# A change to a kernel

A Trainium2 kernel in raw Bass for eight cores. Each change is traced through the code before it is run; then its result is given, and at the end why.

## The inputs

From the reference program:

~~~python
D_MODEL = 2048
BATCH = 4
SEQ = 2048
DEPTH = 1
GRID_W = 64
CTX_LEN = 256
HEAD_DIM = 128
N_Q_HEADS = 12
N_KV_HEADS = 4
Q_PER_KV = N_Q_HEADS // N_KV_HEADS
N_FOURIER_GROUPS = 4
FOURIER_GROUP_DIM = 128
ATTN_WIDTH = N_Q_HEADS * HEAD_DIM
KV_WIDTH = N_KV_HEADS * HEAD_DIM
FOURIER_WIDTH = N_FOURIER_GROUPS * FOURIER_GROUP_DIM
IN_WIDTH = ATTN_WIDTH + 2 * KV_WIDTH + FOURIER_WIDTH
MIX_WIDTH = ATTN_WIDTH + FOURIER_WIDTH
D_FF = 4 * D_MODEL
Q_BLOCK = 128
ROPE_THETA = 10000.0
ROPE_AXIS_DIM = HEAD_DIM // 2
N_MOD = 6
EPS = 1e-6
kernel_name = "hybrid_gqa_fourier_dit_prefix_layer"
def setup_inputs(seed: int = 0) -> dict:
    key = jax.random.key(seed)
    ks = jax.random.split(key, 16)
    f32 = jnp.float32
    n = lambda k, shape, s: jax.random.normal(k, shape, f32) * s
    return {
        "x": n(ks[0], (BATCH, SEQ, D_MODEL), 1.0),
        "c": n(ks[1], (BATCH, D_MODEL), 1.0),
        "ctx": n(ks[2], (BATCH, CTX_LEN, D_MODEL), 1.0),
        "c_ctx": n(ks[3], (D_MODEL,), 1.0),
        "w_ada": n(ks[4], (DEPTH, D_MODEL, N_MOD * D_MODEL), D_MODEL ** -0.5),
        "b_ada": n(ks[5], (DEPTH, N_MOD * D_MODEL), 0.02),
        "norm1_g": 1.0 + n(ks[6], (DEPTH, D_MODEL), 0.02),
        "w_in": n(ks[7], (DEPTH, D_MODEL, IN_WIDTH), D_MODEL ** -0.5),
        "q_norm_g": 1.0 + n(ks[8], (DEPTH, HEAD_DIM), 0.02),
        "k_norm_g": 1.0 + n(ks[9], (DEPTH, HEAD_DIM), 0.02),
        "w_fourier": n(ks[10], (DEPTH, N_FOURIER_GROUPS, FOURIER_GROUP_DIM, FOURIER_GROUP_DIM), FOURIER_GROUP_DIM ** -0.5),
        "w_out": n(ks[11], (DEPTH, MIX_WIDTH, D_MODEL), MIX_WIDTH ** -0.5),
        "norm2_g": 1.0 + n(ks[12], (DEPTH, D_MODEL), 0.02),
        "w_mlp1": n(ks[13], (DEPTH, D_MODEL, D_FF), D_MODEL ** -0.5),
        "w_mlp2": n(ks[14], (DEPTH, D_FF, D_MODEL), D_FF ** -0.5),
        "final_norm_g": 1.0 + n(ks[15], (D_MODEL,), 0.02),
    }
~~~

## The kernel

This version passes the check below. Parts that the changes do not touch are left out, as marked.

~~~python
import numpy as np
from contextlib import ExitStack
import concourse.bass as bass
import concourse.mybir as mybir
from concourse.bass_utils import run_bass_kernel_spmd
F32 = mybir.dt.float32
BF16 = mybir.dt.bfloat16
ALU = mybir.AluOpType
AF = mybir.ActivationFunctionType
AX = mybir.AxisListType
D = 2048
SEQ = 2048
BATCH = 4
CTX = 256
NOWN = 1024
HD = 128
NQH = 12
NKV = 4
DFF = 8192
EPS = 1e-6
NKEY = 2304
KB = 1024
ARENA_BYTES = 207 * KB + 768
SCALE = float(HD) ** -0.5
GH = NQH // NKV
NT = 18
NB = 16
NPAIR = 9
NUNIT = 32
NSTEP = NUNIT * NPAIR
NQK = 42
QKU = [(t, 3) for t in range(NT)] + [(t, cb) for cb in range(3) for t in range(8)]
ADAORD = (2, 3, 5)
NADA = 73
def rope_no(u):
    return u if u < 16 else u - 2
def pool_adds(u):
    return u + 1 if u < 16 else 16 if u < 18 else u - 1
def ada_ticks():
    out = []
    for m in ADAORD:
        out += [('mm', m, kc) for kc in range(16)] + [('row', m, 0)]
        if m == 3:
            out += [('sel', m, 0)]
        else:
            for jb in range(4):
                out += [('bc', m, jb), ('add', m, jb)]
            out += [('nil', m, 0)]
    return out
def four_ticks():
    out = [('w', n, g, 0) for n in range(2) for g in range(4)]
    for hq in range(2):
        for g in range(4):
            out += [('f', hq, g, c) for c in range(4)] + [('x', hq, g, 0)] + [('s', hq, g, c) for c in range(4)]
            out += [('o', hq, g, 0), ('o', hq, g, 1)]
    return out
# ... lines 57 to 105 left out
def build_program():
    nc = bass.Bass("TRN2", target_bir_lowering=False)
    def din(name, shape, dt=F32):
        return nc.dram_tensor(name, list(shape), dt, kind="ExternalInput").ap()
# ... lines 110 to 118 left out
    w_in = din("w_in", [D, 3072])
# ... lines 120 to 134 left out
    out_d = nc.dram_tensor("out", [NOWN, D], F32, kind="ExternalOutput").ap()
    with ExitStack() as st:
        arena = st.enter_context(nc.sbuf_tensor("arena", [128, ARENA_BYTES // 4], F32))
        psum = st.enter_context(nc.psum_tensor("psum", [128, 4096], F32))
        def AV(off, nbytes, dt=F32):
            off, nbytes = int(off), int(nbytes)
            assert off % 4 == 0 and nbytes % 4 == 0 and off + nbytes <= ARENA_BYTES, (off, nbytes)
            a = arena[:, off // 4:(off + nbytes) // 4]
            if dt == BF16:
                a = a.bitcast(BF16)
            return a
        def PS(bank):
            return psum[:, bank * 512:(bank + 1) * 512]
        def PSB(bank):
            return psum[:, bank * 512:(bank + 1) * 512].bitcast(BF16)
# ... lines 150 to 155 left out
        STP = AV(o, 1024, BF16).rearrange("p (k m) -> p k m", k=16); o += 1024
# ... lines 157 to 165 left out
        WB = [AV(base, 16 * KB, BF16).rearrange("p (k n) -> p k n", k=16), AV(base + 16 * KB, 16 * KB, BF16).rearrange("p (k n) -> p k n", k=16)]
# ... lines 167 to 169 left out
        VW = 130
# ... lines 171 to 176 left out
        PQ = AV(P0, 8 * KB, BF16).rearrange("p (v c n) -> p v c n", v=2, c=4)
        hT = AV(H0, 72 * KB, BF16).rearrange("p (t k n) -> p t k n", t=NT, k=16)
        XT = [AV(QT0 + i * 8 * KB, 8 * KB) for i in range(4)]
        XN = [AV(o_, 4 * KB, BF16) for o_ in (QT0 + 32 * KB, QT0 + 36 * KB, P0, P0 + 4 * KB)]
        JUNK1 = AV(T0 + 16 * KB, 4 * KB, BF16)
        MODROW1 = AV(QT0 + 40 * KB, 2 * KB)
        VT = [AV(QT0 + ((i + 4) % 8) * 4 * KB, 4 * KB, BF16).rearrange("p (k n) -> p k n", k=16) for i in range(8)]
        UF = [AV(QT0 + 32 * KB + i * 2 * KB, 2 * KB) for i in range(3)]
        ADA1 = [AV(o_, 8 * KB, BF16).rearrange("p (a n) -> p a n", a=2) for o_ in (T0, T0 + 8 * KB, P0 + 8 * KB)]
        ADAK = [AV(QT0 + i * 8 * KB, 8 * KB, BF16).rearrange("p (a n) -> p a n", a=2) for i in (2, 0, 1)]
        ADA2 = [AV(base + i * 8 * KB, 8 * KB, BF16).rearrange("p (a n) -> p a n", a=2) for i in (2, 3, 0, 1)]
        SHB = AV(P0 + 8 * KB, 4 * KB, BF16).rearrange("p (k n) -> p k n", k=16)
        RV = AV(T0, 2 * KB)
        KHI = AV(QT0 + 32 * KB, KB, BF16)
        KROW = AV(P0 + 13 * KB, KB, BF16)
        ONE2 = AV(T0 + 20 * KB, 512, BF16).rearrange("p (a n) -> p a n", a=2)
        sgn = AV(T0 + 20 * KB + 512, 4)
        EXT = AV(P0 + 12 * KB, KB, BF16)[0:3, :]
        UFX = AV(QT0 + 38 * KB, 2 * KB)[0:1, :]
        MODROWK = AV(P0 + 14 * KB, 2 * KB)
        VROW = MODROWK
        SQ = AV(T0, 2 * KB)
        RA = [AV(T0 + 2 * KB + i * 2 * KB, 2 * KB) for i in range(2)]
        RB = [AV(T0 + 6 * KB + i * 2 * KB, 2 * KB) for i in range(2)]
        XB = [AV(T0 + 10 * KB + i * KB, KB, BF16) for i in range(3)]
        ROPE = [AV(T0 + 13 * KB + i * KB, KB).rearrange("p (a n) -> p a n", a=2) for i in range(7)]
        mixT = AV(H0, 32 * KB, BF16).rearrange("p (k n) -> p k n", k=16)
        FT = AV(H0 + 32 * KB, 16 * KB, BF16).rearrange("p (c a n) -> p c a n", c=4, a=2)
        PT = [AV(H0 + 48 * KB + i * 1536, 1536, BF16).rearrange("p (c n) -> p c n", c=2) for i in range(4)]
        ON = [AV(H0 + 54 * KB + i * 768, 768, BF16) for i in range(2)]
        ABT = [AV(H0 + 56 * KB + i * 2 * KB, 2 * KB, BF16).rearrange("p (a n) -> p a n", a=2) for i in range(2)]
# ... lines 208 to 212 left out
        SELR = AV(H0 + 67 * KB, 2 * KB).rearrange("p (j n) -> p j n", j=4)
        ALT = AV(H0 + 69 * KB, 2 * KB, BF16)[0:3, :]
        ACC = [AV(P0, 8 * KB), AV(P0 + 8 * KB, 8 * KB)] + [AV(QT0 + t * 8 * KB, 8 * KB) for t in range(6)]
        E0 = QT0 + 48 * KB
        assert E0 + 12 * KB <= P0
        WOF = AV(H0 + 32 * KB, 16 * KB, BF16).rearrange("p (k n) -> p k n", k=16)
        GT1 = AV(T0 + 4 * KB, 8 * KB)
        GT2 = AV(T0 + 12 * KB, 8 * KB)
        TMPE = [AV(E0 + i * 2 * KB, 2 * KB) for i in range(4)]
# ... lines 222 to 228 left out
        RSC = [AV(H0 + 56 * KB + i * 2 * KB, 2 * KB) for i in range(4)]
        FGB = AV(base, 8 * KB)
        JH = AV(base + 8 * KB, 4 * KB, BF16)
        def st3(n):
            return (n % 32) * 3
        def st12(u):
            return 96 + (u % 13) * 12
        def col(c):
            return stat[:, c:c + 1]
        x3 = lambda ap: ap.rearrange("p (h d) -> p h d", h=4)
        x5 = lambda ap: ap.rearrange("p (h a f d) -> p h a f d", h=4, a=2, f=2)
        def sem(name):
            return st.enter_context(nc.semaphore(name))
# ... lines 242 to 244 left out
        l_adk = [sem('l_adk%d' % i) for i in range(3)]
# ... lines 246 to 255 left out
        p_ada1, d_mrow, p_sel, d_modc, d_gs = sem('p_ada1'), sem('d_mrow'), sem('p_sel'), sem('d_modc'), sem('d_gs')
        p_v, a_vev = sem('p_v'), sem('a_vev')
        d_fold, p_u, a_uf, d_pq = sem('d_fold'), sem('p_u'), sem('a_uf'), sem('d_pq')
        d_shb, p_shk, d_krow = sem('d_shb'), sem('p_shk'), sem('d_krow')
        d_sh, a_sh = sem('d_sh'), sem('a_sh')
        p_qk, a_qst, d_qred, a_ra, d_qrb, d_qcos, d_qctx = (sem('p_qk'), sem('a_qst'), sem('d_qred'), sem('a_ra'), sem('d_qrb'), sem('d_qcos'), sem('d_qctx'))
        g_rope, g_xb, p_qfl, a_qev = sem('g_rope'), sem('g_xb'), sem('p_qfl'), sem('a_qev')
        p_adk, p_vp, d_vrow = sem('p_adk'), sem('p_vp'), sem('d_vrow')
# ... lines 264 to 270 left out
        SHIFT_TICKS = (16, 17)
        U_TICKS = (1, 3, 5, 7)
        NOPEN = 6
        WU_XN = (6, 9, 12, 14)
        FP = ((0, 2), (1, 3), (4, 6), (5, 7))
        UF_DONE = (2, 3, 5, 6)
        ACT_KC = (1, 3, 5, 7, 9, 11, 13, 15)
        DVE_KC = (0, 2, 4, 6, 8, 10, 12, 14)
        LATE_FLIPS = {6: (0,), 7: (1,), 8: (2,), 9: (3, 4, 5), 10: (6,), 11: (7, 8)}
        PIECE_AT = {1: 3, 2: 4, 4: 5, 7: 6, 10: 7}
        K4_TICKS = [0] * 6 + [2 if t in (6, 16) else 1 for t in range(6, NT)]
        def ada1_need(m, p):
            return 16 * ((0 if m == 1 else (3, 3, 2)[p % 3]) + p // 3 + 1)
        def bank_u(n):
            return (18 + n) % 4
        def bank_qk(u):
            return (2 + u) % 4 if u < 4 else u if u < NOPEN else u % 4
        def bank_s(k):
            return 2 - 2 * (k % 2)
        def bank_flip(v):
            return 6 if v == 0 else 4 + (v + 1) % 3
        def a_item(b, j, tg):
            return 8 * b + (4 * tg + j if b == 0 else 2 * j + tg)
        def b7_full(m, a):
            return {2: 3 + a, 3: 7, 5: 8 + a}[m]
        def norm_ahead(t):
            return ((3,), (), (4,), (5,), (6, 7), (8, 9))[t] if t < 6 else (t + 4,) if t + 4 < NT else ()
        def flip_ahead(t):
            return ((2,), (), (3,), (4,), (5,), (6, 7))[t] if t < 6 else (t + 2,) if t + 2 < NT else ()
        def flips_behind(u):
            return LATE_FLIPS[u] if u < 12 else (u - 3,)
        def xt_done(t):
            return 16 * (t // 4 + 1)
        def pe_modulation(e, m, kc, bank, slots, p):
            for jb in range(4):
                ins = e.matmul(PS(bank)[32 * jb:32 * jb + 32, :], lhsT=STP[:, kc, :], rhs=slots[p % len(slots)][:, kc % 2, jb * 512:(jb + 1) * 512],
                               start=kc == 0, stop=kc == 15, skip_group_check=True)
            return ins
        def pe_select(e, bank, row):
            for q in range(4):
                ins = e.matmul(PS(bank)[:, q * 8:(q + 1) * 8], lhsT=row[:, q * 128:(q + 1) * 128], rhs=sel8, start=True, stop=True)
            return ins
        def pe_flip_x(e, t, b0):
            e.wait_ge(d_xn, t + 1)
            for half in range(2):
                if t == 2:
                    e.wait_ge(d_xev, half + 1)
                if t > 2:
                    e.wait_ge(d_xev, 2 * (t - 1) + half + 1)
                for k8 in range(8):
                    kc = half * 8 + k8
                    ins = e.transpose(out=PSB(b0 + half)[:, k8 * 128:(k8 + 1) * 128], in_=XN[t % 4][:, kc * 128:(kc + 1) * 128], identity=ident)
                ins.then_inc(p_xfl, 1)
        def pe_ada1(e, m, kc):
            if kc % 2 == 0:
                e.wait_ge(l_ada[(kc // 2) % 3], ada1_need(m, kc // 2))
            if kc == 0 and m == 0:
                e.wait_ge(d_modc, 1)
            ins = pe_modulation(e, m, kc, 7, ADA1, kc // 2)
            if kc % 2 or kc == 15:
                ins.then_inc(p_ada1, 1)
        def pe_tokens(e):
# ... lines 333 to 338 left out
            for kc in (14, 15):
                pe_ada1(e, 1, kc)
            e.wait_ge(d_mrow, 1)
            e.wait_ge(l_cst, 80)
            pe_select(e, 7, MODROW1).then_inc(p_sel, 1)
            kc = 0
            for t in range(NT):
# ... lines 346 to 372 left out
        def pe_fourier_input(e):
            kc = 4
            for c, pair in enumerate(FP):
                for a, i in enumerate(pair):
                    n = 2 * c + a
                    pe_project_u(e, i, n)
                    if n in U_TICKS:
                        pe_ada1(e, 0, kc)
                        pe_ada1(e, 0, kc + 1)
                        kc += 2
        def pe_qk_flip(e, u, bank):
            if u in (16, 17):
                e.wait_ge(d_qctx, u - 15)
            else:
                e.wait_ge(g_xb, pool_adds(u))
            for h in range(4):
                ins = e.transpose(out=PSB(bank)[:, h * 128:(h + 1) * 128], in_=XB[u % 3][:, h * 128:(h + 1) * 128], identity=ident)
            return ins
        def pe_adk(e, tick):
            if tick < 16:
                if tick % 2 == 0:
                    e.wait_ge(l_adk[(tick // 2) % 3], 16 * (tick // 6 + 1))
                if tick == 0:
                    e.wait_ge(d_modc, 2)
                ins = pe_modulation(e, 4, tick, 7, ADAK, tick // 2)
                if tick % 2:
                    ins.then_inc(p_adk, 1)
            elif tick == 17:
                e.wait_ge(d_mrow, 3)
                pe_select(e, 7, MODROWK).then_inc(p_sel, 1)
        def pe_qk_unit(e, u, t, slot, ending):
            for k in range(16):
                ins = e.matmul(PS(bank_qk(u)), lhsT=hT[:, t, k, :], rhs=WB[slot][:, k, :], start=k == 0, stop=ending and k == 15)
            if ending:
                ins.then_inc(p_qk, 1)
        def pe_k_row(e, u, t):
            e.matmul(PS(bank_qk(u)), lhsT=ONE2[:, 1 if t >= 16 else 0, :], rhs=KROW, start=False, stop=True).then_inc(p_qk, 1)
        def pe_shift_rows(e):
            for k in range(16):
                e.matmul(PS(6)[0:64, :], lhsT=SHB[:, k, 0:64], rhs=WB[1][:, k, :], start=k == 0, stop=k == 15, skip_group_check=True)
                ins = e.matmul(PS(6)[64:128, :], lhsT=SHB[:, k, 64:128], rhs=WB[0][:, k, :], start=k == 0, stop=k == 15, skip_group_check=True)
            ins.then_inc(p_shk, 1)
        def pe_value_row(e):
            e.wait_ge(d_shb, 5)
            e.wait_ge(l_wb[0], 64)
            e.wait_ge(d_modc, 3)
            for k in range(16):
                ins = e.matmul(PS(7), lhsT=SHB[:, k, :], rhs=WB[0][:, k, :], start=k == 0, stop=k == 15)
            ins.then_inc(p_vp, 1)
        def pe_k_first(e):
            e.wait_ge(l_wb[0], 32)
            for u in range(NOPEN):
                if u == 0:
                    e.wait_ge(a_uf, 5)
                elif u == 1:
                    e.wait_ge(d_pq, 7)
                elif u == 2:
                    e.wait_ge(a_uf, 6)
                elif u == 3:
                    e.wait_ge(d_pq, 9)
                pe_qk_unit(e, u, u, 0, False)
                if u == 2:
                    pe_ada1(e, 0, 12)
                    pe_ada1(e, 0, 13)
                if u == 4:
                    pe_ada1(e, 0, 14)
                    pe_ada1(e, 0, 15)
            e.wait_ge(d_mrow, 2)
            pe_select(e, 7, MODROW1).then_inc(p_sel, 1)
            e.wait_ge(d_shb, 4)
            pe_shift_rows(e)
            pe_adk(e, 0)
            pe_adk(e, 1)
            e.wait_ge(d_krow, 2)
            for u in range(NOPEN):
                pe_k_row(e, u, u)
        def pe_qk(e):
            pe_k_first(e)
            tick = 2
            for u, (t, cb) in enumerate(QKU):
                if u < NOPEN:
                    continue
                slot = (0, 1, 0, 1)[0 if cb == 3 else cb + 1]
                if cb < 3 and t == 0:
                    e.wait_ge(l_wb[slot], (80, 48, 96)[cb])
                if u == NT:
                    e.wait_ge(d_sh, 8)
                    e.wait_ge(a_sh, 8)
                e.wait_ge(a_ra, u - 5 if u < 10 else u - 3)
                pe_qk_unit(e, u, t, slot, cb < 3)
                if cb == 3:
                    pe_k_row(e, u, t)
                for v in flips_behind(u):
                    if v == 0:
                        e.wait_ge(d_krow, 4)
                    if v == 1:
                        e.wait_ge(a_qev, 1)
                    if v == 2 or v == 3:
                        e.wait_ge(a_ra, v + 3)
                    if v >= 4:
                        e.wait_ge(a_qev, v - 2)
                    pe_qk_flip(e, v, bank_flip(v)).then_inc(p_qfl, 1)
                for _ in range(K4_TICKS[t] if cb == 3 else 1 if cb == 0 and t >= 1 else 0):
                    pe_adk(e, tick)
                    tick += 1
        def pe_scores(e, k):
            ui, pr = divmod(k, NPAIR)
            qt, kh = divmod(ui, NKV)
            b0 = bank_s(k)
            if k == 0:
                e.wait_ge(a_ra, NQK - 2)
                e.wait_ge(a_qev, NT + 1)
            if k == 1:
                e.wait_ge(a_ra, NQK)
                e.wait_ge(a_qev, NQK - 3)
            if k >= 2:
                e.wait_ge(a_pt, k - 1)
            if pr == 0 and qt >= 5:
                e.wait_ge(d_b6, qt - 4)
            for i in range(2):
                ch = pr * 2 + i
                ins = e.matmul(PS(b0 + i)[:, 0:GH * 128].rearrange("p (g n) -> p g n", g=GH), lhsT=kT[:, kh, ch * 128:(ch + 1) * 128],
                               rhs=qT[:, kh * GH:(kh + 1) * GH, qt * 128:(qt + 1) * 128], start=True, stop=True)
            ins.then_inc(p_s, 1)
# ... lines 497 to 510 left out
        def pe_ada2(e, what, m, a, t7):
# ... lines 512 to 520 left out
            elif what == 'sel':
                e.wait_ge(d_b7, t7)
                pe_select(e, 7, MODROW2).then_inc(p_b7, 1)
            elif what == 'bc':
                e.wait_ge(d_b7, t7)
                e.wait_ge(l_selr, 16)
                e.matmul(PS(7), lhsT=SELR[:, a, :], rhs=MODROW2, start=True, stop=True).then_inc(p_b7, 1)
        def pe_fourier(e, what, x, g, c, t6):
            if what == 'w':
# ... lines 530 to 553 left out
        def pe_attention_flip(e, ui, t6):
            e.wait_ge(d_b6, t6)
            e.wait_ge(d_on, 2 * ui + 2)
            for g in range(GH):
                ins = e.transpose(out=PSB(6)[:, g * 128:(g + 1) * 128], in_=ON[ui % 2][:, g * 128:(g + 1) * 128], identity=ident)
            ins.then_inc(p_b6, 1)
# ... lines 560 to 679 left out
        def act_root(e, src, c, k, chain, junk):
            e.activation(out=junk, in_=src, func=AF.Square, accum_out=col(c)).then_inc(chain, 1)
            e.wait_ge(chain, 3 * k + 1)
            e.activation(out=col(c + 1), in_=col(c), func=AF.Ln, scale=1.0 / D, bias=EPS).then_inc(chain, 1)
            e.wait_ge(chain, 3 * k + 2)
            e.activation(out=col(c + 2), in_=col(c + 1), func=AF.Exp, scale=-0.5).then_inc(chain, 1)
        def act_norm_x(e, t):
            e.wait_ge(l_xt[t % 4], xt_done(t))
            act_root(e, XT[t % 4], st3(t), t, a_xst, JUNK1)
        def act_v(e, t):
            e.wait_ge(p_v, t + 1)
            e.copy(out=V1[:, t, :, 0:128], in_=PS(t % 4).rearrange("p (h d) -> p h d", h=NKV)).then_inc(a_vev, 1)
        def act_tokens(e):
# ... lines 693 to 703 left out
            act_v(e, NT - 1)
        def act_shift(e, kc):
            v = hT[:, 0:8, kc, :]
            e.activation(out=v, in_=v, func=AF.Identity, bias=modcol[:, 0, kc, 0:1], scale=1.0).then_inc(a_sh, 1)
        def act_fourier_input(e):
            for c in range(4):
                n = 2 * c
                if c == 0:
                    e.wait_ge(p_xfl, 36)
                    e.wait_ge(l_cst, 80)
                e.wait_ge(p_u, n + 1)
                if c >= 2:
                    e.wait_ge(d_pq, (3, 5)[c - 2])
                e.copy(out=UF[c % 2], in_=PS(bank_u(n))).then_inc(a_uf, 1)
                if c % 2 == 0:
                    e.mul(out=UF[2], in_=PS(bank_u(n)), mul=fcol[:, c * 4 + 2:c * 4 + 3]).then_inc(a_uf, 1)
        def act_qk_scale(e, u):
            c, ra = st12(u), RA[u % 2]
            e.wait_ge(a_qst, 3 * u + 3)
            if u >= 2:
                e.wait_ge(g_xb, pool_adds(u - 2))
            if u in (18, 19):
                e.wait_ge(d_qctx, u - 17)
            for h in range(4):
                ins = e.activation(out=ra[:, h * 128:(h + 1) * 128], in_=PS(bank_qk(u))[:, h * 128:(h + 1) * 128], func=AF.Copy, scale=col(c + 8 + h))
            ins.then_inc(a_ra, 1)
        def act_qk(e):
            for u, (t, cb) in enumerate(QKU):
                c = st12(u)
                e.wait_ge(p_qk, u + 1)
                if u == 0:
                    e.wait_ge(d_modc, 2)
                if u >= 1:
                    e.wait_ge(d_qred, u)
# ... lines 738 to 740 left out
                if u >= 3:
                    v = u - 3
                    tv, cv = QKU[v]
                    e.wait_ge(p_qfl, v + 1)
                    if v == 0:
                        e.wait_ge(d_krow, 4)
                        e.wait_ge(p_u, 8)
                    if v == NT:
                        e.wait_ge(p_adk, 8)
                    dst = kT[:, :, tv * 128:(tv + 1) * 128] if cv == 3 else qT[:, cv * 4:(cv + 1) * 4, tv * 128:(tv + 1) * 128]
                    e.copy(out=dst, in_=PSB(bank_flip(v))[:, 0:512].rearrange("p (h n) -> p h n", h=4)).then_inc(a_qev, 1)
                e.wait_ge(d_qred, u + 1)
                e.activation(out=stat[:, c + 4:c + 8], in_=stat[:, c:c + 4], func=AF.Ln, scale=1.0 / HD, bias=EPS).then_inc(a_qst, 1)
                e.wait_ge(a_qst, 3 * u + 2)
                e.activation(out=stat[:, c + 8:c + 12], in_=stat[:, c + 4:c + 8], func=AF.Exp, scale=-0.5).then_inc(a_qst, 1)
                if 5 <= u < 13:
                    e.wait_ge(p_qk, 8)
                    act_shift(e, ACT_KC[u - 5])
            act_qk_scale(e, NQK - 1)
        def act_attention(e):
            for k in range(NSTEP):
                b0 = bank_s(k)
                e.wait_ge(p_s, k + 1)
                if k >= 4:
                    e.wait_ge(p_pv, k - 3)
                src = psum[:, b0 * 512:(b0 + 2) * 512].rearrange("p (c n) -> p c n", c=2)[:, :, 0:GH * 128]
                e.activation(out=PT[k % 4], in_=src, func=AF.Exp, scale=SCALE).then_inc(a_pt, 1)
        def act_n2flip(e, g, kps):
            for kp in kps:
                kc = kp * 2 + 1
                e.wait_ge(p_n2, 8 * g + kp + 1)
                e.wait_ge(d_n2e, 8 * g + kp + 1)
                e.activation(out=h2T[:, kc, g * 512:(g + 1) * 512], in_=PSB(4 + kp % 4)[:, 512:1024], func=AF.Identity,
                             scale=gs[:, 2, kc:kc + 1], bias=modcol[:, 3, kc, 0:1]).then_inc(a_n2e, 1)
# ... lines 775 to 809 left out
        def act_square(e, t, lo, hi, quarter, c, done):
            e.wait_ge(d_bacc, 2 * (16 * (NB - 2) + 2 * t) + quarter + (2 if lo == 0 else 1))
            if done:
                e.wait_ge(a_fs, done)
            e.activation(out=JH[:, lo:hi], in_=ACC[t][:, lo:hi], func=AF.Square, accum_out=col(c)).then_inc(a_fs, 1)
# ... lines 815 to 855 left out
        def dve_norm_x(e, t):
            c = st3(t)
            e.wait_ge(a_xst, 3 * t + 3)
            if t >= 4:
                e.wait_ge(p_xfl, 2 * (t - 4) + 2)
            e.tensor_scalar(out=XN[t % 4], in0=XT[t % 4], scalar1=col(c + 2), scalar2=None, op0=ALU.mult).then_inc(d_xn, 1)
        def dve_flip_x(e, t, b0):
            k = 1 if t >= 16 else 0
            for half in range(2):
                e.wait_ge(p_xfl, 2 * t + half + 1)
                e.tensor_tensor(out=hT[:, t, half * 8:(half + 1) * 8, :], in0=PSB(b0 + half).rearrange("p (k n) -> p k n", k=8),
                                in1=gs[:, k, half * 8:(half + 1) * 8].unsqueeze(2).to_broadcast([128, 8, 128]), op=ALU.mult).then_inc(d_xev, 1)
        def dve_columns(e, m, bank, done):
            e.tensor_tensor(out=modcol[:, m].rearrange("p (j q) r -> p q j r", q=4), in0=PS(bank)[:, 0:32].rearrange("p (q j r) -> p q j r", q=4, j=4),
                            in1=bcol[:, m].rearrange("p (j q) -> p q j", q=4).unsqueeze(3).to_broadcast([128, 4, 4, 2]), op=ALU.add).then_inc(done, 1)
        def dve_gs(e, k, m, r, gcol):
            e.scalar_tensor_tensor(out=gs[:, k, :], in0=modcol[:, m, :, r], scalar=1.0, in1=gcol, op0=ALU.add, op1=ALU.mult).then_inc(d_gs, 1)
# ... lines 873 to 902 left out
        def dve_fold(e, i):
            t = (i // 4) * 8 + i % 4
            e.scalar_tensor_tensor(out=VT[i], in0=hT[:, t + 4], scalar=fcol[:, 16:17],
                                   in1=hT[:, t], op0=ALU.mult, op1=ALU.add).then_inc(d_fold, 1)
        def dve_shift(e, kc):
            v = hT[:, 0:8, kc, :]
            e.tensor_scalar(out=v, in0=v, scalar1=modcol[:, 0, kc, 0:1], scalar2=None, op0=ALU.add).then_inc(d_sh, 1)
        def dve_fourier_input(e):
            e.wait_ge(d_xn, NT)
            e.wait_ge(d_xev, 2 * NT)
            dve_fold(e, 0)
            dve_fold(e, 2)
            for c, (n_, m_) in enumerate(FP):
# ... lines 916 to 921 left out
                for v in range(2):
                    ucur = UF[2] if v == 1 and c % 2 == 0 else UF[c % 2]
                    e.scalar_tensor_tensor(out=PQ[:, v, c, :], in0=PS(bank), scalar=fcol[:, c * 4 + v:c * 4 + v + 1], in1=ucur,
                                           op0=ALU.mult, op1=ALU.add).then_inc(d_pq, 1)
                if c == 0:
                    e.tensor_copy(out=UFX, in_=PS(bank)[0:1, :]).then_inc(d_pq, 1)
        def dve_k_first(e):
            e.wait_ge(p_ada1, 14)
            e.memset(SHB, 0.0).then_inc(d_shb, 1)
            e.wait_ge(p_ada1, 16)
            e.tensor_copy(out=MODROW1, in_=PS(7)).then_inc(d_mrow, 1)
            e.wait_ge(p_sel, 2)
            dve_columns(e, 0, 7, d_modc)
            e.wait_ge(d_modc, 2)
            e.wait_ge(d_shb, 1)
            e.tensor_copy(out=SHB[:, :, 0:3], in_=modcol[:, 0, :, 0:1].to_broadcast([128, 16, 3])).then_inc(d_shb, 1)
            e.tensor_copy(out=SHB[:, :, 64:66], in_=modcol[:, 0, :, 0:1].to_broadcast([128, 16, 2])).then_inc(d_shb, 1)
            e.tensor_copy(out=SHB[:, :, 96:98], in_=modcol[:, 0, :, 1:2].to_broadcast([128, 16, 2])).then_inc(d_shb, 1)
            e.wait_ge(p_shk, 1)
            e.wait_ge(d_pq, 9)
            e.tensor_copy(out=KHI, in_=PS(6)).then_inc(d_krow, 1)
            e.wait_ge(d_krow, 1)
            e.wait_ge(d_init, 7)
            e.scalar_tensor_tensor(out=KROW, in0=KHI, scalar=sgn, in1=PS(6), op0=ALU.mult, op1=ALU.add).then_inc(d_krow, 1)
            e.scalar_tensor_tensor(out=EXT, in0=KHI[0:3, :], scalar=sgn[0:3, :], in1=PS(6)[0:3, :], op0=ALU.mult, op1=ALU.add).then_inc(d_krow, 1)
            e.wait_ge(d_krow, 3)
            e.tensor_copy(out=EXT[0:1, :], in_=UFX).then_inc(d_krow, 1)
        def dve_qk_two(e, u):
            t, cb = QKU[u]
            ra, rb, xb = RA[u % 2], RB[u % 2], XB[u % 3]
            e.wait_ge(a_ra, u + 1)
            if t < 16:
                r = rope_no(u)
                rope = ROPE[r % 7]
                sin4 = rope[:, 1, :].rearrange("p (a f d) -> p a f d", a=2, f=2)
                e.wait_ge(g_rope, r + 1)
                if u >= 2:
                    e.wait_ge(g_xb, pool_adds(u - 2))
                for f in range(2):
                    e.tensor_tensor(out=x5(rb)[:, :, :, f, :], in0=x5(ra)[:, :, :, 1 - f, :], in1=sin4[:, :, f, :].unsqueeze(1).to_broadcast([128, 4, 2, 32]),
                                    op=ALU.mult).then_inc(d_qrb, 1)
                e.wait_ge(d_qrb, 2 * r + 2)
                e.tensor_tensor(out=x3(ra), in0=x3(ra), in1=rope[:, 0, :].unsqueeze(1).to_broadcast([128, 4, 128]), op=ALU.mult).then_inc(d_qcos, 1)
            else:
                e.wait_ge(p_qfl, u - 2)
                e.wait_ge(l_qkg, 16)
                e.tensor_tensor(out=x3(xb), in0=x3(ra), in1=qkg[:, 2, :].unsqueeze(1).to_broadcast([128, 4, 128]), op=ALU.mult).then_inc(d_qctx, 1)
        def dve_qk(e):
            dve_k_first(e)
            tick = 2
            for u, (t, cb) in enumerate(QKU):
                c = st12(u)
                e.wait_ge(a_qst, 3 * u + 1)
                e.tensor_reduce(out=stat[:, c:c + 4], in_=x3(SQ), axis=AX.X, op=ALU.add).then_inc(d_qred, 1)
                if u >= 1:
                    dve_qk_two(e, u - 1)
                if 5 <= u < 13:
                    e.wait_ge(p_qk, 8)
                    dve_shift(e, DVE_KC[u - 5])
                for _ in range(K4_TICKS[t] if cb == 3 else 1 if cb == 0 and t >= 1 else 0):
                    if tick == 16:
                        e.wait_ge(p_adk, 8)
                        e.tensor_copy(out=MODROWK, in_=PS(7)).then_inc(d_mrow, 1)
                    if tick == 17:
                        e.wait_ge(p_sel, 3)
                        dve_columns(e, 4, 7, d_modc)
                    tick += 1
                if cb == 0 and t == 5:
                    e.wait_ge(d_modc, 3)
                    dve_gs(e, 2, 4, 0, g2col)
                    e.tensor_tensor(out=dcol, in0=modcol[:, 0, :, 1], in1=modcol[:, 0, :, 0], op=ALU.subtract).then_inc(d_gs, 1)
                    e.wait_ge(d_gs, 4)
                    e.tensor_copy(out=SHB[:, :, 32:33], in_=dcol.unsqueeze(2)).then_inc(d_shb, 1)
            dve_qk_two(e, NQK - 1)
            e.wait_ge(p_vp, 1)
            e.tensor_copy(out=VROW, in_=PS(7)).then_inc(d_vrow, 1)
        def dve_attention(e):
            for k in range(NSTEP):
                for it, t6, t7 in PLAN[k]:
# ... lines 1001 to 1013 left out
                    elif it[0] == 'ada':
# ... lines 1015 to 1021 left out
                        elif what == 'add':
                            g = (GT1 if m == 2 else GT2)[:, a * 512:(a + 1) * 512]
                            e.wait_ge(p_b7, b7_full(m, a))
                            e.wait_ge(l_gt[0 if m == 2 else 1], 16)
                            e.tensor_tensor(out=g, in0=PS(7), in1=g, op=ALU.add).then_inc(d_b7, 1)
                    elif it[0] == 'four':
                        what, x, g, c = it[1:]
# ... lines 1029 to 1055 left out
        def dve_n2flip(e, g, kps):
            for kp in kps:
                kc = kp * 2
                e.wait_ge(p_n2, 8 * g + kp + 1)
                e.tensor_scalar(out=h2T[:, kc, g * 512:(g + 1) * 512], in0=PSB(4 + kp % 4)[:, 0:512], scalar1=gs[:, 2, kc:kc + 1],
                                scalar2=modcol[:, 3, kc, 0:1], op0=ALU.mult, op1=ALU.add).then_inc(d_n2e, 1)
        def dve_n2x(e, t):
            e.wait_ge(a_n2, 3 * t + 3)
            e.tensor_scalar(out=XN2[t % 4], in0=ACC[t], scalar1=col(st3(50 + t) + 2), scalar2=None, op0=ALU.mult).then_inc(d_n2x, 1)
# ... lines 1065 to 1090 left out
        def dve_down(e, idx, t, cp):
            b0 = 4 + (idx % 2) * 2
            for ci in range(2):
                cb = cp * 2 + ci
                ca = slice(cb * 512, (cb + 1) * 512)
                e.wait_ge(p_b, 2 * idx + ci + 1)
                if idx < 16:
                    e.wait_ge(d_oacc, 64)
                else:
                    e.wait_ge(d_bacc, 2 * (idx - 16) + ci + 1)
                e.tensor_tensor(out=ACC[t][:, ca], in0=PS(b0 + ci), in1=ACC[t][:, ca], op=ALU.add).then_inc(d_bacc, 1)
        def dve_finish(e, t, lo, hi):
            e.wait_ge(a_fs, 5 * t + 5 if t < 7 else 42)
            if t == 0 and lo == 0:
                e.wait_ge(l_fg, 16)
            e.scalar_tensor_tensor(out=ACC[t][:, lo:hi], in0=ACC[t][:, lo:hi], scalar=col(st3(58 + 2 * t) + 2), in1=FGB[:, lo:hi],
                                   op0=ALU.mult, op1=ALU.mult).then_inc(d_fin, 1)
        def dve_mlp(e):
# ... lines 1109 to 1122 left out
            dve_finish(e, 7, 1536, 2048)
        def pool_w(e, s, src):
            e.dma_start(out=WB[s], in_=src.rearrange("(k p) n -> p k n", p=128)).then_inc(l_wb[s], 16)
        def pool_ada(e, m, p, slot, done):
            e.dma_start(out=slot, in_=w_ada[p * 256:p * 256 + 256, m * D:(m + 1) * D].rearrange("(a p) n -> p a n", p=128)).then_inc(done, 16)
        def pool_tokens(e):
            e.dma_start(out=ident, in_=ident_d[:, :]).then_inc(l_ident, 16)
# ... lines 1130 to 1134 left out
            for q in range(4):
                e.wait_ge(d_xn, WU_XN[q])
                e.dma_start(out=WB[1][:, q * 4:(q + 1) * 4, :], in_=w_in[q * 512:(q + 1) * 512, 5 * 512:6 * 512].rearrange("(k p) n -> p k n", p=128)).then_inc(l_wb[1], 16)
            for p in range(8):
                e.wait_ge(p_ada1, (7, 8, 6)[p] if p < 3 else 8 + p - 2)
                if p == 0:
                    e.wait_ge(d_xn, 15)
                if p == 6:
                    e.wait_ge(p_v, NT)
                    pool_w(e, 0, w_in[:, 3 * 512:4 * 512])
                pool_ada(e, 0, p, ADA1[p % 3], l_ada[p % 3])
        def pool_gains(e, u):
            if u < NQK and QKU[u][0] < 16:
                r, gi = rope_no(u), 2 if QKU[u][1] == 3 else 0
                if r == 0:
                    e.wait_ge(l_qkg, 16)
                e.wait_ge(l_rope[r % 7], 16 * (r // 7 + 1))
                e.tensor_tensor(out=ROPE[r % 7], in0=ROPE[r % 7], in1=qkg[:, gi:gi + 2, :], op=ALU.mult).then_inc(g_rope, 1)
        def pool_xb(e, u):
            if QKU[u][0] < 16:
                e.wait_ge(d_qcos, rope_no(u) + 1)
                if u >= 3:
                    e.wait_ge(p_qfl, u - 2)
                e.tensor_tensor(out=XB[u % 3], in0=RA[u % 2], in1=RB[u % 2], op=ALU.add).then_inc(g_xb, 1)
        def pool_qk(e):
            for p in range(3):
                e.wait_ge(p_u, (3, 7, 8)[p])
                pool_ada(e, 4, p, ADAK[p], l_adk[p])
            for u, (t, cb) in enumerate(QKU):
                if u == 0:
                    pool_gains(e, 0)
                    pool_gains(e, 1)
                pool_gains(e, u + 2)
                if u >= 1:
                    pool_xb(e, u - 1)
                if u in PIECE_AT:
                    p = PIECE_AT[u]
                    e.wait_ge(p_adk, p - 2)
                    pool_ada(e, 4, p, ADAK[p % 3], l_adk[p % 3])
                if u == 3:
                    e.wait_ge(p_shk, 1)
                    pool_w(e, 1, w_in[:, 0:512])
                if u == NT - 1:
                    e.wait_ge(p_qk, NT)
                    pool_w(e, 0, w_in[:, 512:1024])
                    e.dma_start(out=FT, in_=dft_d.rearrange("(c p) a n -> p c a n", p=128)).then_inc(l_ft, 16)
                    e.dma_start(out=ALT, in_=alt_d[:, :]).then_inc(l_alt, 16)
                if t == 7 and cb == 0:
                    e.wait_ge(p_qk, NT + 8)
                    pool_w(e, 1, w_in[:, 1024:1536])
                if t == 7 and cb == 1:
                    e.wait_ge(p_qk, NT + 16)
                    pool_w(e, 0, w_in[:, 4 * 512:5 * 512])
            pool_xb(e, NQK - 1)
        def pool_attention(e):
            for p in range(4):
                if p == 0:
                    e.wait_ge(p_qk, NQK)
                if p == 2:
                    e.wait_ge(p_vp, 1)
# ... lines 1195 to 1205 left out
        def pool_w2(e, b):
            r0 = b * 512
            if b % 2 == 0:
                e.dma_start(out=W2S0, in_=w2[r0:r0 + 512, :].rearrange("(a p) n -> p a n", p=128)).then_inc(l_w2[0], 16)
            else:
                e.dma_start(out=W2S1, in_=w2[r0:r0 + 384, :].rearrange("(a p) n -> p a n", p=128)).then_inc(l_w2[1], 16)
                e.dma_start(out=W2C[1][3], in_=w2[r0 + 384:r0 + 512, :]).then_inc(l_w2[1], 16)
        def pool_gate(e, b):
            e.wait_ge(l_w2[b % 2], (16, 32)[b % 2] * (b // 2 + 1))
            for j in range(4):
                e.tensor_tensor(out=W2C[b % 2][j], in0=W2C[b % 2][j], in1=GT2, op=ALU.mult).then_inc(g_w2, 1)
        def pool_mlp(e):
            e.wait_ge(p_adb, 24)
# ... lines 1219 to 1248 left out
        def sp_x(e, t):
            src = x_own[t * 128:(t + 1) * 128, :] if t < 8 else x_oth[(t - 8) * 128:(t - 7) * 128, :] if t < 16 else ctx_in[(t - 16) * 128:(t - 15) * 128, :]
            if t >= 4:
                e.wait_ge(d_xn, t - 3)
            e.dma_start(out=XT[t % 4], in_=src).then_inc(l_xt[t % 4], 16)
# ... lines 1254 to 1318 left out
            def _(e):
                pe_tokens(e)
                pe_fourier_input(e)
                pe_qk(e)
                pe_attention(e)
                pe_output(e)
                pe_mlp(e)
            @block.scalar
            def _(e):
                act_tokens(e)
                act_fourier_input(e)
                act_qk(e)
                act_attention(e)
                act_output(e)
                act_mlp(e)
            @block.vector
            def _(e):
                dve_tokens(e)
                dve_fourier_input(e)
                dve_qk(e)
                dve_attention(e)
                dve_output(e)
                dve_mlp(e)
            @block.gpsimd
            def _(e):
                pool_tokens(e)
                pool_qk(e)
                pool_attention(e)
                pool_mlp(e)
            @block.sync
            def _(e):
                sp_tokens(e)
                sp_rope(e)
                sp_attention(e)
                sp_mlp(e)
    return nc
def _order(half):
    cls = []
    for q in range(2):
        n = np.arange(q, 512, 2)
        m = np.where(n == 0, 512, 1024 - n)
        cls.append(np.concatenate([n, m, n + 1024, m + 1024]))
    return cls[half], cls[1 - half]
def _own_order(half):
    return _order(half)[0]
_CONST_CACHE = {}
# ... lines 1365 to 1378 left out
    for half in range(2):
# ... lines 1380 to 1412 left out
_PROG = {}
def _in_maps(x, c, ctx, c_ctx, w_ada, b_ada, norm1_g, w_in, q_norm_g, k_norm_g, w_fourier,
             w_out, norm2_g, w_mlp1, w_mlp2, final_norm_g):
    K = _consts()
    f = np.float32
    A = lambda a: np.ascontiguousarray(np.asarray(a, dtype=f))
# ... lines 1419 to 1427 left out
        w_in=A(w_in[0]), qkg=A(np.broadcast_to(gains[None], (128, 4, 128))),
# ... lines 1429 to 1434 left out
        b, half = core // 2, core % 2
# ... lines 1436 to 1446 left out
def kernel(**inputs):
    if 'nc' not in _PROG:
        _PROG['nc'] = build_program()
    nc = _PROG['nc']
    maps = _in_maps(**inputs)
    res = run_bass_kernel_spmd(nc, maps, core_ids=list(range(8)))
    out = np.zeros((BATCH, SEQ, D), np.float32)
    for core in range(8):
        b, half = core // 2, core % 2
        out[b, _own_order(half)] = res.results[core]["out"]
    return out
~~~

## The check

Each version is built for the chip and then run in the instruction-level simulator with its race detector on. The run must end, and the outputs must be finite and agree with the reference within bounds. A version can fail by a data race, a semaphore race, a deadlock, NaN or inf, wrong values, a read of memory that it has not written, or a refusal by the build. The simulator fills memory that was never written with NaN and refuses most reads of bytes that still belong to an earlier tile.

## Change 1, to the kernel above

~~~diff
--- before.py
+++ after.py
@@ -274,21 +274,23 @@
         WU_XN = (6, 9, 12, 14)
         FP = ((0, 2), (1, 3), (4, 6), (5, 7))
         UF_DONE = (2, 3, 5, 6)
-        ACT_KC = (1, 3, 5, 7, 9, 11, 13, 15)
-        DVE_KC = (0, 2, 4, 6, 8, 10, 12, 14)
-        LATE_FLIPS = {6: (0,), 7: (1,), 8: (2,), 9: (3, 4, 5), 10: (6,), 11: (7, 8)}
-        PIECE_AT = {1: 3, 2: 4, 4: 5, 7: 6, 10: 7}
-        K4_TICKS = [0] * 6 + [2 if t in (6, 16) else 1 for t in range(6, NT)]
+        ACT_KC = (1, 3, 5, 7, 9, 11)
+        DVE_KC = (0, 2, 4, 6, 8, 10, 12, 13, 14, 15)
+        DVE_SHIFTS = {6: 2, 7: 2, 8: 2, 9: 2, 10: 1, 11: 1}
+        MID_FLIPS = {9: (2,), 10: (3,), 13: (7,), 17: (12,), 18: (13,), 19: (15,)}
+        LATE_FLIPS = {6: (), 7: (0,), 8: (1,), 9: (), 10: (4,), 11: (5,), 12: (6,), 13: (8,), 14: (9,), 15: (10,), 16: (11,), 17: (), 18: (14,), 19: (16,), 20: (17,)}
+        PIECES_AT = {0: (3, 4, 5), 6: (6,), 9: (7,)}
+        QK_BANKS = [2, 3, 0, 1, 4, 5] + [(2, 3, 0, 1, 4)[i % 5] for i in range(20)] + [u % 4 for u in range(26, NQK)]
         def ada1_need(m, p):
             return 16 * ((0 if m == 1 else (3, 3, 2)[p % 3]) + p // 3 + 1)
         def bank_u(n):
             return (18 + n) % 4
         def bank_qk(u):
-            return (2 + u) % 4 if u < 4 else u if u < NOPEN else u % 4
+            return QK_BANKS[u]
         def bank_s(k):
             return 2 - 2 * (k % 2)
         def bank_flip(v):
-            return 6 if v == 0 else 4 + (v + 1) % 3
+            return 7 if v < 3 else 7 - 2 * (v % 2) if v < 23 else 4 + v % 2
         def a_item(b, j, tg):
             return 8 * b + (4 * tg + j if b == 0 else 2 * j + tg)
         def b7_full(m, a):
@@ -298,7 +300,11 @@
         def flip_ahead(t):
             return ((2,), (), (3,), (4,), (5,), (6, 7))[t] if t < 6 else (t + 2,) if t + 2 < NT else ()
         def flips_behind(u):
-            return LATE_FLIPS[u] if u < 12 else (u - 3,)
+            return LATE_FLIPS[u] if u < 21 else (u - 3,)
+        def k_ticks(u):
+            return 1 if 7 <= u < 18 or u == 20 else 0
+        def bank_taken(u):
+            return max(v for v in range(u) if QK_BANKS[v] == QK_BANKS[u])
         def xt_done(t):
             return 16 * (t // 4 + 1)
         def pe_modulation(e, m, kc, bank, slots, p):
@@ -381,6 +387,14 @@
                         pe_ada1(e, 0, kc + 1)
                         kc += 2
         def pe_qk_flip(e, u, bank):
+            if u == 0:
+                e.wait_ge(d_krow, 5)
+            elif u < 3:
+                e.wait_ge(a_qev, u)
+            elif u in (3, 24):
+                e.wait_ge(a_ra, (6, 26)[u // 24])
+            else:
+                e.wait_ge(a_qev, u - 1)
             if u in (16, 17):
                 e.wait_ge(d_qctx, u - 15)
             else:
@@ -392,25 +406,21 @@
             if tick < 16:
                 if tick % 2 == 0:
                     e.wait_ge(l_adk[(tick // 2) % 3], 16 * (tick // 6 + 1))
-                if tick == 0:
-                    e.wait_ge(d_modc, 2)
-                ins = pe_modulation(e, 4, tick, 7, ADAK, tick // 2)
+                ins = pe_modulation(e, 4, tick, 6, ADAK, tick // 2)
                 if tick % 2:
                     ins.then_inc(p_adk, 1)
             elif tick == 17:
                 e.wait_ge(d_mrow, 3)
-                pe_select(e, 7, MODROWK).then_inc(p_sel, 1)
-        def pe_qk_unit(e, u, t, slot, ending):
-            for k in range(16):
+                pe_select(e, 6, MODROWK).then_inc(p_sel, 1)
+        def pe_qk_half(e, u, t, slot, half, ending):
+            for k in range(half * 8, half * 8 + 8):
                 ins = e.matmul(PS(bank_qk(u)), lhsT=hT[:, t, k, :], rhs=WB[slot][:, k, :], start=k == 0, stop=ending and k == 15)
-            if ending:
-                ins.then_inc(p_qk, 1)
+            return ins
         def pe_k_row(e, u, t):
             e.matmul(PS(bank_qk(u)), lhsT=ONE2[:, 1 if t >= 16 else 0, :], rhs=KROW, start=False, stop=True).then_inc(p_qk, 1)
-        def pe_shift_rows(e):
+        def pe_shift_row(e, slot):
             for k in range(16):
-                e.matmul(PS(6)[0:64, :], lhsT=SHB[:, k, 0:64], rhs=WB[1][:, k, :], start=k == 0, stop=k == 15, skip_group_check=True)
-                ins = e.matmul(PS(6)[64:128, :], lhsT=SHB[:, k, 64:128], rhs=WB[0][:, k, :], start=k == 0, stop=k == 15, skip_group_check=True)
+                ins = e.matmul(PS(7), lhsT=SHB[:, k, :], rhs=WB[slot][:, k, :], start=k == 0, stop=k == 15)
             ins.then_inc(p_shk, 1)
         def pe_value_row(e):
             e.wait_ge(d_shb, 5)
@@ -430,7 +440,8 @@
                     e.wait_ge(a_uf, 6)
                 elif u == 3:
                     e.wait_ge(d_pq, 9)
-                pe_qk_unit(e, u, u, 0, False)
+                pe_qk_half(e, u, u, 0, 0, False)
+                pe_qk_half(e, u, u, 0, 1, False)
                 if u == 2:
                     pe_ada1(e, 0, 12)
                     pe_ada1(e, 0, 13)
@@ -439,16 +450,19 @@
                     pe_ada1(e, 0, 15)
             e.wait_ge(d_mrow, 2)
             pe_select(e, 7, MODROW1).then_inc(p_sel, 1)
+            for tick in range(4):
+                pe_adk(e, tick)
             e.wait_ge(d_shb, 4)
-            pe_shift_rows(e)
-            pe_adk(e, 0)
-            pe_adk(e, 1)
+            pe_shift_row(e, 0)
+            pe_adk(e, 4)
+            pe_adk(e, 5)
             e.wait_ge(d_krow, 2)
             for u in range(NOPEN):
                 pe_k_row(e, u, u)
+            pe_shift_row(e, 1)
         def pe_qk(e):
             pe_k_first(e)
-            tick = 2
+            tick = 6
             for u, (t, cb) in enumerate(QKU):
                 if u < NOPEN:
                     continue
@@ -456,25 +470,23 @@
                 if cb < 3 and t == 0:
                     e.wait_ge(l_wb[slot], (80, 48, 96)[cb])
                 if u == NT:
-                    e.wait_ge(d_sh, 8)
-                    e.wait_ge(a_sh, 8)
-                e.wait_ge(a_ra, u - 5 if u < 10 else u - 3)
-                pe_qk_unit(e, u, t, slot, cb < 3)
+                    e.wait_ge(d_sh, 10)
+                    e.wait_ge(a_sh, 6)
+                e.wait_ge(a_ra, bank_taken(u) + 1)
+                for half in range(2):
+                    ins = pe_qk_half(e, u, t, slot, half, cb < 3)
+                    if half == 1 and cb < 3:
+                        ins.then_inc(p_qk, 1)
+                    if half == 0:
+                        for v in MID_FLIPS.get(u, ()):
+                            pe_qk_flip(e, v, bank_flip(v)).then_inc(p_qfl, 1)
                 if cb == 3:
                     pe_k_row(e, u, t)
-                for v in flips_behind(u):
-                    if v == 0:
-                        e.wait_ge(d_krow, 4)
-                    if v == 1:
-                        e.wait_ge(a_qev, 1)
-                    if v == 2 or v == 3:
-                        e.wait_ge(a_ra, v + 3)
-                    if v >= 4:
-                        e.wait_ge(a_qev, v - 2)
-                    pe_qk_flip(e, v, bank_flip(v)).then_inc(p_qfl, 1)
-                for _ in range(K4_TICKS[t] if cb == 3 else 1 if cb == 0 and t >= 1 else 0):
+                for _ in range(k_ticks(u)):
                     pe_adk(e, tick)
                     tick += 1
+                for v in flips_behind(u):
+                    pe_qk_flip(e, v, bank_flip(v)).then_inc(p_qfl, 1)
         def pe_scores(e, k):
             ui, pr = divmod(k, NPAIR)
             qt, kh = divmod(ui, NKV)
@@ -743,7 +755,7 @@
                     tv, cv = QKU[v]
                     e.wait_ge(p_qfl, v + 1)
                     if v == 0:
-                        e.wait_ge(d_krow, 4)
+                        e.wait_ge(d_krow, 5)
                         e.wait_ge(p_u, 8)
                     if v == NT:
                         e.wait_ge(p_adk, 8)
@@ -753,9 +765,8 @@
                 e.activation(out=stat[:, c + 4:c + 8], in_=stat[:, c:c + 4], func=AF.Ln, scale=1.0 / HD, bias=EPS).then_inc(a_qst, 1)
                 e.wait_ge(a_qst, 3 * u + 2)
                 e.activation(out=stat[:, c + 8:c + 12], in_=stat[:, c + 4:c + 8], func=AF.Exp, scale=-0.5).then_inc(a_qst, 1)
-                if 5 <= u < 13:
-                    e.wait_ge(p_qk, 8)
-                    act_shift(e, ACT_KC[u - 5])
+                if 8 <= u < 14:
+                    act_shift(e, ACT_KC[u - 8])
             act_qk_scale(e, NQK - 1)
         def act_attention(e):
             for k in range(NSTEP):
@@ -939,12 +950,17 @@
             e.tensor_copy(out=SHB[:, :, 96:98], in_=modcol[:, 0, :, 1:2].to_broadcast([128, 16, 2])).then_inc(d_shb, 1)
             e.wait_ge(p_shk, 1)
             e.wait_ge(d_pq, 9)
-            e.tensor_copy(out=KHI, in_=PS(6)).then_inc(d_krow, 1)
+            e.tensor_copy(out=KHI, in_=PS(7)).then_inc(d_krow, 1)
             e.wait_ge(d_krow, 1)
             e.wait_ge(d_init, 7)
-            e.scalar_tensor_tensor(out=KROW, in0=KHI, scalar=sgn, in1=PS(6), op0=ALU.mult, op1=ALU.add).then_inc(d_krow, 1)
-            e.scalar_tensor_tensor(out=EXT, in0=KHI[0:3, :], scalar=sgn[0:3, :], in1=PS(6)[0:3, :], op0=ALU.mult, op1=ALU.add).then_inc(d_krow, 1)
+            e.scalar_tensor_tensor(out=KROW, in0=KHI, scalar=sgn, in1=PS(7), op0=ALU.mult, op1=ALU.add).then_inc(d_krow, 1)
+        def dve_fourier_row(e):
+            e.wait_ge(p_shk, 2)
+            e.wait_ge(d_krow, 2)
+            e.tensor_copy(out=KHI, in_=PS(7)).then_inc(d_krow, 1)
             e.wait_ge(d_krow, 3)
+            e.scalar_tensor_tensor(out=EXT, in0=KHI[0:3, :], scalar=sgn[0:3, :], in1=PS(7)[0:3, :], op0=ALU.mult, op1=ALU.add).then_inc(d_krow, 1)
+            e.wait_ge(d_krow, 4)
             e.tensor_copy(out=EXT[0:1, :], in_=UFX).then_inc(d_krow, 1)
         def dve_qk_two(e, u):
             t, cb = QKU[u]
@@ -968,23 +984,27 @@
                 e.tensor_tensor(out=x3(xb), in0=x3(ra), in1=qkg[:, 2, :].unsqueeze(1).to_broadcast([128, 4, 128]), op=ALU.mult).then_inc(d_qctx, 1)
         def dve_qk(e):
             dve_k_first(e)
-            tick = 2
+            tick = 6
+            shifts = 0
             for u, (t, cb) in enumerate(QKU):
                 c = st12(u)
                 e.wait_ge(a_qst, 3 * u + 1)
                 e.tensor_reduce(out=stat[:, c:c + 4], in_=x3(SQ), axis=AX.X, op=ALU.add).then_inc(d_qred, 1)
                 if u >= 1:
                     dve_qk_two(e, u - 1)
-                if 5 <= u < 13:
+                if u == 1:
+                    dve_fourier_row(e)
+                for _ in range(DVE_SHIFTS.get(u, 0)):
                     e.wait_ge(p_qk, 8)
-                    dve_shift(e, DVE_KC[u - 5])
-                for _ in range(K4_TICKS[t] if cb == 3 else 1 if cb == 0 and t >= 1 else 0):
+                    dve_shift(e, DVE_KC[shifts])
+                    shifts += 1
+                for _ in range(k_ticks(u)):
                     if tick == 16:
                         e.wait_ge(p_adk, 8)
-                        e.tensor_copy(out=MODROWK, in_=PS(7)).then_inc(d_mrow, 1)
+                        e.tensor_copy(out=MODROWK, in_=PS(6)).then_inc(d_mrow, 1)
                     if tick == 17:
                         e.wait_ge(p_sel, 3)
-                        dve_columns(e, 4, 7, d_modc)
+                        dve_columns(e, 4, 6, d_modc)
                     tick += 1
                 if cb == 0 and t == 5:
                     e.wait_ge(d_modc, 3)
@@ -1164,16 +1184,15 @@
                 if u == 0:
                     pool_gains(e, 0)
                     pool_gains(e, 1)
+                for p in PIECES_AT.get(u, ()):
+                    e.wait_ge(p_adk, p - 2)
+                    pool_ada(e, 4, p, ADAK[p % 3], l_adk[p % 3])
+                if u == 1:
+                    e.wait_ge(p_shk, 2)
+                    pool_w(e, 1, w_in[:, 0:512])
                 pool_gains(e, u + 2)
                 if u >= 1:
                     pool_xb(e, u - 1)
-                if u in PIECE_AT:
-                    p = PIECE_AT[u]
-                    e.wait_ge(p_adk, p - 2)
-                    pool_ada(e, 4, p, ADAK[p % 3], l_adk[p % 3])
-                if u == 3:
-                    e.wait_ge(p_shk, 1)
-                    pool_w(e, 1, w_in[:, 0:512])
                 if u == NT - 1:
                     e.wait_ge(p_qk, NT)
                     pool_w(e, 0, w_in[:, 512:1024])
~~~

### Trace

1. Hunks in order.
   - Constants: ACT_KC shrinks to 6 chunks and DVE_KC grows to 10. DVE_SHIFTS, MID_FLIPS, PIECES_AT and QK_BANKS are new, and LATE_FLIPS is rewritten. `bank_flip` uses banks 7, 5 and 4.
   - `k_ticks` and `bank_taken` are new; `flips_behind` changes its limit to 21.
   - `pe_qk_flip` gains waits on d_krow, a_qev and a_ra.
   - `pe_adk` moves from bank 7 to bank 6 and loses its d_modc wait.
   - `pe_qk_unit` becomes halves. `pe_shift_rows` becomes two `pe_shift_row` calls in bank 7 (p_shk reaches 2).
   - `pe_k_first` runs ticks 0..5. The `pe_qk` loop has mid and late flips.
   - ACT waits d_krow 5 and shifts at u 8..13.
   - DVE splits off `dve_fourier_row` (d_krow reaches 5); its ticks read bank 6.
   - Pool issues pieces and the WB[1] load earlier.

2. Are flips issued in index order, as p_qfl requires? At u=7: 0; 8: 1; 9 mid: 2; 10 mid: 3, late 4; 11: 5; 12: 6; 13 mid 7, late 8; 14: 9; 15: 10; 16: 11; 17 mid 12; 18 mid 13, late 14; 19 mid 15, late 16; 20: 17; 21: 18, then u-3. All 0..38 appear once and in order.

3. Are project banks reused safely? QK_BANKS from u=6: 2,3,0,1,4,2,3,0,1,4,... with u=25 on 4, u=26 on 2. The new wait is `e.wait_ge(a_ra, bank_taken(u) + 1)`. Unit 11 takes bank 2 from unit 6 and waits 7; unit 10 takes bank 4 from unit 4 and waits 5; unit 28 takes bank 0 from 23 and waits 24. a_ra counts scale(u) as u+1, and scale is printed as a reader of `PS(bank_qk(u))`. Each wait covers the right unit.

4. Can those waits stall? Scale k-1 appears to run in ACT iteration k (lines 738 to 740 are left out), after iteration k-1's `e.wait_ge(p_qfl, v + 1)`, so a_ra k needs p_qfl k-3. Unit 11 needs a_ra 7, hence flip 3, issued mid 10. Unit 15 needs a_ra 11, hence flip 7, mid 13. Unit 20 needs a_ra 16, hence flip 12, mid 17. Unit 23 needs flip 15, mid 19. Nothing circular inside the loop.

5. Flip banks. Flips 0,1,2 share bank 7 and wait d_krow 5, a_qev 1, a_qev 2. Flip 3 takes bank 5 from unit 5 and waits a_ra 6. Flip 4 waits a_qev 3, which covers flip 2. Flip 23 on bank 5 waits a_qev 22, covering 21. Flip 24 takes bank 4 from unit 25 with a_ra 26. Flip 25 waits 24, covering 23. Bank ownership holds for every flip of this loop.

6. Shift rows. `pe_shift_row(e, 0)` writes K products in all rows of bank 7 after d_shb 4, which follows d_modc 2, so the earlier `dve_columns` read is over. KROW's rows 0..2 now hold K values instead of Fourier values. The earlier KROW already had nonzero data there, so ONE2 must be zero in those rows for that version to be right; its initialisation is left out. The second call follows `e.wait_ge(d_krow, 2)`, so DVE's bank 7 reads are complete. EXT uses the second product, d_krow 4, then UFX makes 5. Flip 0 waits 5. Pool's overwrite of WB[1] waits p_shk 2. Ordered.

7. Modulation in bank 6. The last earlier readers there could be the x flips on DVE. PE passes d_mrow 2 first, and DVE issued that after `e.wait_ge(d_xev, 2 * NT)`. Ticks 0..5 use pieces 0..2; pieces 3, 4, 5 wait p_adk 1, 2, 3. Tick 6 waits l_adk[0] 32; tick 14 waits l_adk[1] 48, matching pieces 1, 4, 7. `k_ticks` gives ticks 6..16 at u=7..17 and 17 at u=20, equal on PE and DVE. Tick 16 reads bank 6 after p_adk 8. Pool's piece 6 waits p_adk 4, reached at u=8. Closed.

8. Shifts. DVE makes 2+2+2+2+1+1 = 10 and ACT makes 6; PE waits 10 and 6. ACT's removed p_qk 8 wait is replaced at u=8 by `e.wait_ge(p_qk, u + 1)`, that is 9. The chunk lists cover 0..15 once.

9. Are the waits moved into `pe_qk_flip` right for every caller? The loop stops at u=41 with `flips_behind(41)` = (38,). Units 39, 40 and 41, with (t, cb) = (5,2), (6,2), (7,2), are flipped elsewhere. `pe_qk_flip` takes a bank argument and returns the instruction with no increment, and the scores wait `if pr == 0 and qt >= 5: e.wait_ge(d_b6, qt - 4)`: one bank 6 evacuation each before qt=5, 6 and 7. That matches the three remaining Q columns, evacuated by DVE during attention. The call itself lies in the partly left-out pe_attention.

10. What does the helper now demand there? For u=39: a_qev 38. For u=40: a_qev 39. For u=41: `e.wait_ge(a_qev, u - 1)`, a_qev 40.

11. Who increments a_qev? The copy in `act_qk`, guarded by `if u >= 3` with v = u-3, u up to 41. So v is 0..38: 39 increments. After the loop only `act_qk_scale(e, NQK - 1)` follows, and `act_attention`, printed whole, increments only a_pt. `pe_scores` at k=1 agrees: `e.wait_ge(a_qev, NQK - 3)` takes 39 as complete. No printed line can raise a_qev to 40.

12. Is there another way for unit 41 to reach qT? ACT's copies end at v=38, so the score waits on d_b6 are the only printed trace of the last three. Formerly the a_qev waits sat in the `pe_qk` loop, so an outside caller on bank 6 did not inherit them; now it does. With flip 41 made through the helper, PE waits on a_qev 40 for ever. ACT then waits on p_s, DVE on PE's products, and the run stops.

13. Remaining place: `pe_value_row` writes bank 7, last read for flip 22. PE has already waited at least a_qev 37 in flip 38, so no conflict there. Bank 6 at flip 39 follows g_xb of unit 39, which follows DVE's columns read at u=20.

14. Weighing: the loop's banks, counts and orders hold, and the earlier phases should run. The fault is the inherited wait for a count of 40 on a semaphore that ends at 39, certain on every schedule if the left-out attention code uses `pe_qk_flip` for unit 41, as its bank argument and the d_b6 waits indicate. The forecast is a hang in attention.

Verdict before the run: it deadlocks (chance of passing: 12 in 100).

### Result

The version deadlocked.

~~~text
DeadlockException: Deadlock detected!
simulate(): machine quiescent with 5 timeline(s) still parked — deadlock:
  Core 0: PE is stuck at I-2229 (EventSemaphore, just before kernel.py:403): a_qev (Sem178) is 39 and must be >= 40. Everything found on this core that adds to it has run; ACT I-11994 (TensorCopy, kernel.py:763) is the last in program order.
  Core 0: SP is stuck at I-17000 (EventSemaphore, just before kernel.py:1308): d_on (Sem185) is 0 and must be >= 6. DVE I-14370 (Reciprocal, kernel.py:1068) would add 1, but comes 3 instructions after I-14367, where DVE is stuck; 63 more instructions would add to it.
  Core 0: ACT is stuck at I-12034 (EventSemaphore, just before kernel.py:778): p_s (Sem182) is 11 and must be >= 12. PE I-2237 (Matmult, kernel.py:506) would add 1, but comes 8 instructions after I-2229, where PE is stuck; 276 more instructions would add to it.
  Core 0: DVE is stuck at I-14367 (EventSemaphore, just before kernel.py:1024): p_b6 (Sem186) is 2 and must be >= 3. PE I-2234 (Matmult, kernel.py:403) would add 1, but comes 5 instructions after I-2229, where PE is stuck; 58 more instructions would add to it.
  Core 0: PL is stuck at I-16668 (EventSemaphore, just before kernel.py:1147): p_adb (Sem190) is 0 and must be >= 1. PE I-2405 (Matmult, kernel.py:312) would add 1, but comes 176 instructions after I-2229, where PE is stuck; 23 more instructions would add to it.
~~~

## Trying a fix

Steps 9 to 12 found it: flip 41, made outside the loop, inherits the helper's wait for a_qev 40, while ACT's last copy, v = 38, leaves 39. The new wait can stop at the flips that `act_qk` evacuates; the last three take bank 6.

~~~diff
--- before.py
+++ after.py
@@ -394,5 +394,5 @@
             elif u in (3, 24):
                 e.wait_ge(a_ra, (6, 26)[u // 24])
-            else:
+            elif u < NQK - 3:
                 e.wait_ge(a_qev, u - 1)
             if u in (16, 17):
~~~

Flips 4 to 38 keep their waits, except 24 with its own; flips 39 to 41 return to the attention code's own order. Flip 39's g_xb wait follows DVE's bank 6 column read at u = 20, so dropping a_qev there frees nothing. The remaining risk is a fault in attention or later that the deadlock hid, since the changed banks 4, 5 and 7 are used there too. Chance of passing: 88 in 100.

The patched version passed the check.

The pass confirms that the unreachable wait in flip 41 was the only fault the check could find. Flips 39 and 40 asked for 38 and 39, which are reached, so their waits did not have to go; the patched version was not run on a chip. It cures: the unreachable count is no longer asked for, and no order is added. Nothing of the change is given up. That `d_b6` orders flips 40 and 41 rests partly on left-out lines of `pe_attention`. The printed code shows another place to mend: the waits could go back to the calls in the `pe_qk` loop.

## Why change 1 failed

A wait above the last count that a semaphore reaches never ends; the rule comes from the code. Before the change the flip waits stood in the `pe_qk` loop, whose last flip is 38, and in the form `v - 2`, so no printed wait exceeded the total. The code settles that a chip would hang too, since no instruction there makes the 40th increment. Not run on a chip.

The trace in hindsight. Steps 9 to 12 decided it, and their counts hold. Step 9 inferred the outside caller from the bank argument and the `d_b6` waits, with part of `pe_attention` left out; PE's stop inside the helper, just before kernel.py:403, confirms it. Step 4 placed the scales from left-out lines, step 6 inferred zero rows in `ONE2`, and step 7 guessed bank 6's earlier readers. The stall lies after all of `act_qk`'s copies, so the loop's waits did not block. The patched version, unchanged there, passed with right values and no race reported.

To carry over. When waits move from a call site into a shared helper, list every caller and compare the largest count asked for with the total that the increments reach.
